# A change to a kernel

A Trainium2 kernel in raw Bass. Each change is traced through the code before it is run; then its result is given, and at the end why.

## The inputs

From the reference program:

~~~python
D_MODEL = 1024
BATCH = 1
SEQ = 256
DEPTH = 1
N_BRANCH = 4
BRANCH_W = D_MODEL // 4
HEAD_DIM = 64
POOL_WINDOWS = (2, 4, 8, 16)
POOL_GROUP = BRANCH_W // len(POOL_WINDOWS)
FOX_HEADS = BRANCH_W // HEAD_DIM
DSA_HEADS = BRANCH_W // HEAD_DIM
IDX_HEADS = 4
IDX_DIM = 64
DSA_TOPK = 256
CONV_W = 31
CONV_CH = BRANCH_W
N_GROUPS = 4
EXPERTS_PER_GROUP = 4
N_EXPERTS = N_GROUPS * EXPERTS_PER_GROUP
TOP_K_INNER = 2
D_FF_EXPERT = D_MODEL // 2
Q_BLOCK = 128
LN_EPS = 1e-5
NEG_INF = -1e30
DEEPNORM_ALPHA = (2.0 * DEPTH) ** 0.25
DEEPNORM_BETA = (8.0 * DEPTH) ** -0.25
SPLIT_SIZES = (
    BRANCH_W,
    FOX_HEADS * HEAD_DIM,
    FOX_HEADS * HEAD_DIM,
    FOX_HEADS * HEAD_DIM,
    FOX_HEADS,
    DSA_HEADS * HEAD_DIM,
    HEAD_DIM,
    HEAD_DIM,
    IDX_HEADS * IDX_DIM,
    IDX_DIM,
    IDX_HEADS,
    2 * CONV_CH,
    N_BRANCH * D_MODEL,
)
P_TOTAL = sum(SPLIT_SIZES)
kernel_name = "hybrid_pool_fox_dsa_conv_hmoe_deepnorm"
def setup_inputs(seed: int = 0) -> dict:
    key = jax.random.key(seed)
    ks = jax.random.split(key, 32)
    L, D = DEPTH, D_MODEL
    f32 = jnp.float32
    nrm = lambda k, shape, s: (jax.random.normal(k, shape, f32) * s)
    return {
        "x": nrm(ks[0], (BATCH, SEQ, D), 1.0),
        "ln_in_g": 1.0 + nrm(ks[1], (D,), 0.05),
        "ln_in_b": nrm(ks[2], (D,), 0.05),
        "w_in": nrm(ks[3], (L, D, P_TOTAL), D ** -0.5),
        "b_forget": 3.0 + nrm(ks[4], (L, FOX_HEADS), 0.5),
        "b_gate": nrm(ks[5], (L, N_BRANCH * D), 0.1),
        "pool_w": nrm(ks[6], (L, len(POOL_WINDOWS), POOL_GROUP, POOL_GROUP), POOL_GROUP ** -0.5),
        "pool_scale": 1.0 + nrm(ks[7], (L, BRANCH_W), 0.1),
        "conv_dw": nrm(ks[8], (L, CONV_W, CONV_CH), CONV_W ** -0.5),
        "conv_b": nrm(ks[9], (L, CONV_CH), 0.02),
        "conv_ln_g": 1.0 + nrm(ks[10], (L, CONV_CH), 0.05),
        "conv_ln_b": nrm(ks[11], (L, CONV_CH), 0.05),
        "w_branch": nrm(ks[12], (L, N_BRANCH, BRANCH_W, D), BRANCH_W ** -0.5),
        "w_out": nrm(ks[13], (L, D, D), D ** -0.5 * DEEPNORM_BETA),
        "ln1_g": 1.0 + nrm(ks[14], (L, D), 0.05),
        "ln1_b": nrm(ks[15], (L, D), 0.05),
        "router_g": nrm(ks[16], (L, D, N_GROUPS), D ** -0.5),
        "router_g_b": nrm(ks[17], (L, N_GROUPS), 0.01),
        "router_e": nrm(ks[18], (L, D, N_EXPERTS), D ** -0.5),
        "router_e_b": nrm(ks[19], (L, N_EXPERTS), 0.01),
        "expert_w_gate": nrm(ks[20], (L, N_EXPERTS, D, D_FF_EXPERT), D ** -0.5),
        "expert_w_up": nrm(ks[21], (L, N_EXPERTS, D, D_FF_EXPERT), D ** -0.5),
        "expert_w_down": nrm(ks[22], (L, N_EXPERTS, D_FF_EXPERT, D), D_FF_EXPERT ** -0.5 * DEEPNORM_BETA),
        "ln2_g": 1.0 + nrm(ks[23], (L, D), 0.05),
        "ln2_b": nrm(ks[24], (L, D), 0.05),
    }
def setup_inputs(seed=0):
    import zlib
    import numpy as np
    out = dict(_drawn_inputs(seed))
    spreads = {}
    factors = {'b_forget': 37.096,
     'b_gate': 3.403,
     'conv_b': 5.38,
     'conv_ln_g': 3.383,
     'conv_ln_b': 5.323,
     'router_g_b': 24.32,
     'router_e_b': 24.201}
    for name, (base, spread) in spreads.items():
        noise = np.random.default_rng([zlib.crc32(name.encode()), seed]).standard_normal(out[name].shape)
        drawn = base * np.exp(spread * noise) if base else spread * noise
        out[name] = __import__('jax').numpy.asarray(drawn.astype(out[name].dtype))
    for name, factor in factors.items():
        out[name] = (out[name] * factor).astype(out[name].dtype)
    return out
~~~

## The kernel

This version passes the check below. Parts that the changes do not touch are left out, as marked.

~~~python
import concourse.bass as bass
from concourse import mybir
from contextlib import ExitStack
def hybrid_trunk_kernel(nc: bass.Bass, a: dict, out: bass.AP):
    F32 = mybir.dt.float32
    I32 = mybir.dt.int32
    ALU = mybir.AluOpType
    ACT = mybir.ActivationFunctionType
    AX = mybir.AxisListType
    P = 128
    T, D = a["x"].shape[1], a["x"].shape[2]
    TB = T // P
    KC = D // P
# ... lines 14 to 21 left out
    NG = a["router_g"].shape[2]
    NE = a["router_e"].shape[2]
# ... lines 24 to 36 left out
    ALPHA = 2.0 ** 0.25
# ... lines 38 to 54 left out
    vec_src, ROW, at = [], {}, 0
# ... lines 56 to 64 left out
        ROW[name] = at
        vec_src.append((at, src))
        at += src.shape[0]
    NROW = at
    NIN = 2 * KC
    ctx = ExitStack()
    with ctx:
        def sb(name, shape, dt=F32):
            return ctx.enter_context(nc.sbuf_tensor(name, shape, dt))
        def sem(name):
            return ctx.enter_context(nc.semaphore(name))
        SLOTS = 6
        RING = 8
        with ExitStack() as rooms:
            rounded = [rooms.enter_context(nc.sbuf_tensor(f"rounded{i}", [P, KC * HALF], mybir.dt.float32r))
# ... lines 80 to 85 left out
        def early(part, shape, rows=P):
            n = 1
            for d in shape:
                n *= d
            at = place[part]
            place[part] += n
            assert place[part] <= (1 if part == 0 else 2) * KC * HALF
            v = (xflat if part == 3 else gflat)[0:rows, at:at + n]
            if len(shape) == 2:
                v = v.rearrange("p (a b) -> p a b", b=shape[1])
            if len(shape) == 3:
                v = v.rearrange("p (a b c) -> p a b c", b=shape[1], c=shape[2])
            return v
        hT = sb("hT", [P, KC, T])
        lnp = sb("lnp", [P, 2, D])
        work = sb("work", [P, TB, D])
        ln1p = sb("ln1p", [P, 2, D])
        hn = sb("hn", [P, TB, D])
        vrows = early(0, [P], NROW)
        NGATE = NB * KC
        grows = early(0, [P], NGATE)
        vcol = sb("vcol", [P, NROW + NGATE])
        ident = sb("ident", [P, P])
        tri = sb("tri", [P, 3 * P])
        lflat = ln1p[:, :, :].rearrange("p a n -> p (a n)")
        causal = lflat[:, 0:T]
        dist = lflat[:, T:2 * T]
        disti = early(0, [T]).bitcast(I32)
        rcnt = early(3, [2, T])
        slot_no = sb("slot_no", [P, CAP])
        desc4 = sb("desc4", [P, NG])
# ... lines 117 to 122 stand in the diff
        dqT = early(3, [2, T])
        dkT = early(3, [T])
        fqT = early(0, [2, T])
        fkT = early(1, [2, T])
        fv = early(1, [TB, BW])
        misc = sb("misc", [P, TB, DH + 2 * NH])
        wflat = work[:, :, :].rearrange("p a n -> p (a n)")
        poolv, *pooled = [wflat[:, i * 2 * (PADP + T):(i + 1) * 2 * (PADP + T)]
                          .rearrange("p (c t) -> p c t", c=2) for i in range(3)]
        glu = early(3, [2, T])
        hpad = early(3, [2, PADC + T])
        convy = early(3, [2, T])
        poolT = early(3, [2, T])
        convT = hT[:, 2 * (NB - 1):2 * NB, :]
        fs = sb("fs", [P, 6, TB, NH])
        lsb = early(0, [TB, NH, P])
        cq = sb("cq", [P, TB, NH])
        fbias0 = early(1, [NH, P])
        fbias1 = early(1, [NH, T])
        rel = early(0, [NH, T])
        score = [sb(f"score{b}", [P, (b + 1) * P]) for b in range(TB)]
        top8 = sb("top8", [P, 8])
        logit = [lflat[:, 2 * T:D].rearrange("p (h k) -> p h k", h=NH), early(3, [NH, T])]
        alibi = lflat[:, D:2 * D].rearrange("p (h k) -> p h k", h=NH)
        probT = early(3, [2, NH * P])
# ... lines 148 to 160 stand in the diff
        silu_g = early(2, [DFF])
        assert place[2] <= KC * HALF
        moe_r = rounded[RING + 1]
        moe_at = [0]
        def moe_rounded(n):
            moe_at[0] += n
            return moe_r[:, moe_at[0] - n:moe_at[0]]
        disp = moe_rounded(TB * 4 * CAP).rearrange("p (t e s) -> p t e s", t=TB, e=4)
        comb = moe_rounded(2 * TB * P).rearrange("p (i n) -> p i n", i=2)
        yhi = moe_rounded(D)
        ylo = moe_rounded(D)
        place[2] = KC * HALF + moe_at[0]
        hexp = early(2, [DFF])
        hexT = early(2, [FC * P])
        MERGED_IN = (2, 3, 0, 7)
        h1lo = rounded[RING + 2][:, 0:TB * D].rearrange("p (t n) -> p t n", t=TB)
        h1hi = rounded[RING + 2][:, TB * D:2 * TB * D].rearrange("p (t n) -> p t n", t=TB)
        def by_rows(t):
            return work[:, t, :].rearrange("p (j q i) -> p j i q", i=4, q=P)
        def part_rows(part, t):
            return part[:, t, :].rearrange("p (j i q) -> p j i q", i=4, q=P)
        npass_f = sb("npass_f", [P, 8])
        npass_i = sb("npass_i", [P, 1], I32)
        acc = hn
        bank = ctx.enter_context(nc.psum_tensor("bank", [P, 8, HALF], F32))
# ... lines 186 to 191 left out
        s_small = sem("small_params_loaded")
        s_slot = [sem(f"slot{i}_loaded") for i in range(RING)]
        s_lnp = sem("ln_params_loaded")
# ... lines 195 to 234 left out
        s_lg = sem("logits_ready")
# ... lines 236 to 249 left out
        s_cbr = sem("convolution_branch_ready")
        s_up = sem("branch_projected")
        s_mixp = sem("branch_gated")
        s_mix = sem("branch_merged")
# ... lines 254 to 268 stand in the diff
        s_rank = sem("ranks_in_psum")
        s_tot = sem("expert_totals_in_psum")
        s_tab = sem("tables_ready")
# ... lines 272 to 278 stand in the diff
        m_xga = sem("first_or_third_gathered_chunks_out")
        m_xgd = sem("second_or_fourth_gathered_chunks_out")
        m_g0 = sem("expert_gate_first_chunks_used")
        m_g = sem("expert_gate_in_psum")
# ... lines 283 to 294 left out
        m_ylo = sem("expert_output_rest_rounded")
        m_c = sem("combined_in_psum")
        m_acc = sem("residual_sum_begun_or_added_to")
        s_dch = sem("vector_chain")
# ... lines 299 to 356 left out
        def _(sp):
            for t in range(TB):
                sp.dma_start(work[:, t, :], x_v[:, t, :]).then_inc(s_x[t], 16)
# ... lines 360 to 395 left out
            sp.dma_start(ln1p[:, 0, :], a["ln1_g"][0].partition_broadcast(P)).then_inc(s_lnp, 16)
            sp.dma_start(ln1p[:, 1, :], a["ln1_b"][0].partition_broadcast(P)).then_inc(s_lnp, 16)
# ... lines 398 to 403 left out
            def load_pairs(body, half, first):
                for n in range(first, BODY * 6):
                    before, bpart = divmod(n - RING + BODY * 6, 6)
                    sp.wait_ge(PART_USED[bpart], body * BODY + before - BODY + 1)
                    load_part(sp, half * BODY * 6 + n)
            load_pairs(0, 0, RING)
            load_pairs(1, 1, 0)
            sp.wait_ge(s_np, 1)
            npass = sp.value_load(npass_i[0:1, 0:1], min_val=1, max_val=PASSES)
            with sp.If(npass > 1):
# ... lines 414 to 420 stand in the diff
            sp.dma_start(out_v[:, 0, 0:HALF], work[:, 0, 0:HALF]).then_inc(s_out, 16)
            sp.wait_ge(s_fin, 3)
            sp.dma_start(out_v[:, 1, 0:HALF], work[:, 1, 0:HALF]).then_inc(s_out, 16)
            sp.wait_ge(s_out, 16 * 4)
        @block.gpsimd
        def _(pool):
            n = [0]
            def link(ins):
                n[0] += 1
                ins.then_inc(s_pch, 1)
                pool.wait_ge(s_pch, n[0])
            link(pool.memset(ident[:, :], 0.0))
            pool.affine_select(out=ident[:, :], in_=ident[:, :], compare_op=ALU.not_equal, fill=1.0, base=0,
# ... lines 434 to 442 left out
            link(pool.memset(tri[:, :], 1.0))
            link(pool.affine_select(out=tri[:, :], in_=tri[:, :], compare_op=ALU.is_ge, fill=0.0,
                                    base=-P, pattern=[[1, 3 * P]], channel_multiplier=-1))
            link(pool.iota(disti[:, :], [[1, T]], base=1, channel_multiplier=0))
            for g, w in enumerate(WINDOWS):
# ... lines 448 to 452 left out
            link(pool.iota(disti[:, 0:NG], [[-1, NG]], base=NG, channel_multiplier=0))
            link(pool.tensor_copy(desc4[:, :], disti[:, 0:NG]))
            pool.memset(hpad[:, :, 0:PADC], 0.0).then_inc(s_const, 1)
            def affine(t, dst, lnp, done):
                link(pool.tensor_tensor(dst[:, t, :], work[:, t, :], lnp[:, 0, :], ALU.mult))
                pool.tensor_tensor(dst[:, t, :], dst[:, t, :], lnp[:, 1, :], ALU.add).then_inc(done, 1)
            pw = a["pool_w"][0]
            for g in range(4):
                pool.dma_start(poolw[DH * (g % 2):DH * (g % 2) + DH, g // 2, :], pw[g]).then_inc(s_small, 16)
            pool.dma_start(rbias[:, 0:NG], a["router_g_b"][0].partition_broadcast(P)).then_inc(s_small, 16)
            pool.dma_start(rbias[:, NG:NG + NE], a["router_e_b"][0].partition_broadcast(P)).then_inc(s_small, 16)
# ... lines 464 to 469 stand in the diff
                affine(t, hn, lnp, s_hn)
            pool.wait_ge(s_xT, TB)
            pool.wait_ge(s_hn, TB)
# ... lines 473 to 475 left out
            for name in ("s_val", "s_conv"):
                for q in range(4):
                    c = slice(q * QUARTER, (q + 1) * QUARTER)
# ... lines 479 to 491 stand in the diff
            def root(t):
                nln[0] += 1
                act.wait_ge(s_var, nln[0])
                act.activation(mv[:, t, 3:4], mv[:, t, 2:3], ACT.Sqrt).then_inc(s_std, 1)
            def turned_rows(t, turned, bk, gain, bias, done, k0=0):
                act.wait_ge(turned, t + 1)
                for k in range(k0, k0 + KC // 2):
                    c = k - k0
                    last = act.activation(hT[:, k, t * P:(t + 1) * P],
                                          bank[:, bk + 2 * t + k0 // (KC // 2), c * P:(c + 1) * P],
                                          ACT.Identity, bias=vcol[:, ROW[bias] + k:ROW[bias] + k + 1],
                                          scale=vcol[:, ROW[gain] + k:ROW[gain] + k + 1])
                last.then_inc(done, 1)
# ... lines 505 to 510 left out
            for t in range(TB):
                turned_rows(t, s_xT, 0, "ln_in_g", "ln_in_b", s_hTa)
            loaded(act, "s_idx")
            act.dma_start(lnp[:, 0, :], a["ln_in_g"].partition_broadcast(P)).then_inc(s_lnp, 16)
            act.dma_start(lnp[:, 1, :], a["ln_in_b"].partition_broadcast(P)).then_inc(s_lnp, 16)
# ... lines 516 to 526 left out
            act.activation(iqT[:, :, :], u, ACT.Copy).then_inc(s_uout["iq"], 1)
# ... lines 528 to 534 left out
            act.activation(hT_part[0], hT[:, :, :], ACT.Copy).then_inc(s_hThi, 1)
# ... lines 536 to 545 left out
            act.activation(misc[:, :, :], u[:, :, 0:DH + 2 * NH], ACT.Copy).then_inc(s_uout["misc"], 1)
            relu(0)
            act.wait_ge(s_ls, 1)
            act.activation(fs[:, 2], fs[:, 1], ACT.Exp, scale=-1.0).then_inc(s_lsa, 1)
            u = unit("dq")
            act.activation(dqT[:, :, :], u, ACT.Copy, scale=SCALE).then_inc(s_uout["dq"], 1)
# ... lines 552 to 566 left out
            act.activation(fqT[:, :, :], u, ACT.Copy, scale=SCALE).then_inc(s_uout["fq"], 1)
            u = unit("fk")
            act.activation(fkT[:, :, :], u, ACT.Copy).then_inc(s_uout["fk"], 1)
            unit_rounded("s_conv", 6)
            u = unit("fv")
            act.activation(fv[:, :, :], u, ACT.Copy).then_inc(s_uout["fv"], 1)
            def exps(i):
                b = i % TB
                n = (b + 1) * P
                act.wait_ge(s_lg, i + 1)
                for hh in range(NH):
                    last = act.activation(logit[b][:, hh, 0:n], logit[b][:, hh, 0:n], ACT.Exp,
                                          bias=smx[:, i // TB, b, 0, hh:hh + 1],
# ... lines 580 to 582 left out
            def turned(kc):
# ... lines 584 to 589 left out
                act.activation(probT[:, kc, :], bank[:, 6, :], ACT.Copy).then_inc(s_pTo, 1)
            def branch(i):
                act.wait_ge(s_pv, 2 * (i + 1))
                act.wait_ge(s_hn, TB)
                act.activation(br_part[0][:, 1 + i], bank[:, 7, :].rearrange("p (j t) -> p j t", j=2),
                               ACT.Copy).then_inc(s_att, 1)
# ... lines 596 to 612 left out
            act.activation(poolv[:, :, PADP:PADP + T], u, ACT.Copy).then_inc(s_uout["pool"], 1)
# ... lines 614 to 657 left out
            act.activation(br_part[0][:, 0], poolT, ACT.Copy).then_inc(s_poolo, 1)
# ... lines 659 to 673 left out
            for c in range(2):
                last = act.activation(convT[:, c, :], bank[:, 7, c * T:(c + 1) * T], ACT.Silu,
                                      bias=vcol[:, ROW["conv_ln_b"] + c:ROW["conv_ln_b"] + c + 1],
                                      scale=vcol[:, ROW["conv_ln_g"] + c:ROW["conv_ln_g"] + c + 1])
# ... lines 678 to 680 left out
            act.wait_ge(s_lg, 2 * TB)
# ... lines 682 to 685 left out
            def merged_rounded(c):
                act.wait_ge(s_mix, c + 1)
                act.activation(merged_part(c, 0), gated(c)[:, 0, :], ACT.Copy).then_inc(s_mTo, 1)
            def w_out_rounded(q):
                for j in range(2):
                    c = slice(q * QUARTER, (q + 1) * QUARTER)
                    loaded(act, f"wo{j}")
                    act.activation(rounded[WO_PART[j][0]][:, c], ring[:, SLOT[f"wo{j}"], c], ACT.Copy)\
                        .then_inc(s_wohi, 1)
            for c in range(KC):
                merged_rounded(c)
# ... lines 697 to 717 stand in the diff
            gathered(1).then_inc(m_xgd, 1)
            act.wait_ge(s_np, 1)
            npass = act.value_load(npass_i[0:1, 0:1], min_val=1, max_val=PASSES)
            with act.Fori(0, act.snap(npass * (PAIRS // BODY))) as body:
                for j in range(BODY):
# ... lines 723 to 730 left out
                    act.activation(hexT[:, :], bank[:, 4, :], ACT.Copy).then_inc(m_hTo, 1)
                    act.wait_ge(m_y0, it + 1)
                    act.activation(yhi[:, 0:HALF], bank[:, 5, :], ACT.Copy).then_inc(m_yhi, 1)
# ... lines 734 to 737 left out
                    act.activation(yhi[:, HALF:D], bank[:, 6, :], ACT.Copy).then_inc(m_yhi, 1)
            root(0)
            root(1)
            for t in range(TB):
                act.wait_ge(s_fin, 2 * t + 2)
                act.dma_start(out_v[:, t, HALF:D], work[:, t, HALF:D]).then_inc(s_out, 16)
        @block.tensor
        def _(pe):
# ... lines 746 to 751 left out
            pe.transpose(bank[:, 4, 0:NIN], vrows[0:NIN, :], ident[0:NIN, 0:NIN]).then_inc(s_vT, 1)
            def turn_rows(ready, bk, done):
                for t in range(TB):
                    pe.wait_ge(ready, t + 1)
                    for k in range(KC):
                        c = k % (KC // 2)
                        last = pe.transpose(bank[:, bk + 2 * t + k // (KC // 2), c * P:(c + 1) * P],
                                            work[:, t, k * P:(k + 1) * P], ident[:, :])
                    last.then_inc(done, 1)
# ... lines 761 to 841 left out
            pe.transpose(bank[:, 7, NROW:NROW + NGATE], grows[:, :], ident[0:NGATE, 0:NGATE]).then_inc(s_vT, 1)
# ... lines 843 to 860 left out
            pe.wait_ge(s_lg, 1)
# ... lines 862 to 924 left out
            pe.wait_ge(s_lg, 2)
# ... lines 926 to 931 left out
            pe.wait_ge(s_lg, 3)
# ... lines 933 to 935 left out
            turn(3, 0)
            gate(5, 0)
            turn(3, 1)
# ... lines 939 to 945 stand in the diff
                last = pe.matmul(bank[r, 2 + g % 2, (g // 2) * T:(g // 2 + 1) * T], poolw[r, g // 2, :],
                                 pooled[0][r, g // 2, PADP:PADP + T], start=True, stop=True)
            last.then_inc(s_poolmm, 1)
# ... lines 949 to 952 left out
            for t in range(TB):
                for c in range(2):
                    last = pe.transpose(bank[:, 6, t * T + c * P:t * T + (c + 1) * P],
# ... lines 956 to 961 stand in the diff
                for t in range(TB):
                    last = pe.transpose(bank[:, 7, c * T + t * P:c * T + (t + 1) * P],
                                        glu[:, t, c * P:(c + 1) * P], ident[:, :])
# ... lines 965 to 968 left out
            def up(c):
# ... lines 970 to 974 left out
                if c >= 2:
                    pe.wait_ge(s_mixp, c - 1)
# ... lines 977 to 994 left out
            def out_part(c, t):
                for j in range(2):
                    w = [rounded_slot(i) for i in WO_PART[j]]
                    pe.wait_ge(s_mTlo, c + 1)
                    pe.wait_ge(s_wolo, c // 2 * 2 + j + 1)
                    for mpart, wpart in PRODUCTS:
                        last = pe.matmul(bank[:, 4 + 2 * t + j, :], merged_part(c, mpart)[:, t * P:(t + 1) * P],
                                         w[wpart][:, c, :], start=(c == 0 and mpart == wpart),
                                         stop=(c == KC - 1 and mpart == 1))
                    if c == KC - 1:
                        last.then_inc(s_o, 1)
                if (c, t) == (3, 1):
# ... lines 1007 to 1032 stand in the diff
            o = bank[:, 1, 0:TB * NE]
            pe.matmul(o[:, 0:TB * NE], tri[:, P:2 * P], mask.rearrange("p t e -> p (t e)"),
                      start=True, stop=False)
            pe.matmul(o[:, NE:2 * NE], tri[:, 2 * P:3 * P], mask[:, 0, :], start=False, stop=True)\
                .then_inc(s_rank, 1)
            pe.matmul(bank[:, 7, 0:NE], tri[:, 2 * P:3 * P], mask[:, 0, :], start=True, stop=False)
            pe.matmul(bank[:, 7, 0:NE], tri[:, 2 * P:3 * P], mask[:, 1, :], start=False, stop=True)\
                .then_inc(s_tot, 1)
            def gather(b):
                for k in (2 * b, 2 * b + 1):
                    for t in range(TB):
                        for part in (h1hi, h1lo):
                            last = pe.matmul(bank[:, 2 + b % 2, (k % 2) * 2 * P:(k % 2 + 1) * 2 * P],
                                             part[:, t, k * P:(k + 1) * P],
                                             disp[:, t].rearrange("p e s -> p (e s)"),
                                             start=(t == 0 and part is h1hi), stop=(t == TB - 1 and part is h1lo))
                last.then_inc(m_xg, 1)
            def merge(before, half):
                for t in range(TB):
                    for part in (yhi, ylo):
                        last = pe.matmul(bank[:, MERGED_IN[2 * half + t], :], comb[:, before % 2, t * P:(t + 1) * P],
                                         part[:, half * HALF:(half + 1) * HALF], start=(part is yhi),
                                         stop=(part is ylo))
                    last.then_inc(m_c, 1)
            pe.wait_ge(m_disp, 1)
            pe.wait_ge(s_h1hi, TB)
# ... lines 1059 to 1063 left out
            with pe.Fori(0, pe.snap(npass * (PAIRS // BODY))) as body:
                for j in range(BODY):
# ... lines 1066 to 1074 left out
                    pe.wait_ge(m_acc, it * 4 + 2)
                    for part in range(4):
                        if part == 1:
                            if j % 2 == 0:
                                pe.wait_ge(m_xga, group * 2 + 1)
                                gather(2)
                                pe.wait_ge(m_xgd, group * 2 + 1)
                                gather(3)
                            pe.wait_ge(m_wcur, it + 1)
                            for t in range(TB):
                                pe.transpose(bank[:, 7, t * P:(t + 1) * P], own[:, t].rearrange("p e s -> p (e s)"),
                                             ident[:, :])
# ... lines 1087 to 1093 left out
                        for k in range(FC):
                            if part < 2 and k % 2 == 0:
                                pe.wait_ge((m_xga, m_xgd)[k // 2], group * 2 + 1 + part)
                            for e in range(2):
                                c = P * (j % 2) + CAP * e
                                last = pe.matmul(bank[CAP * e:CAP * e + CAP, part // 2, :],
                                                 xg[:, FC * h + k, c:c + CAP],
                                                 w[:, e, k * HALF:(k + 1) * HALF],
# ... lines 1102 to 1108 stand in the diff
                    hexp_rows = hexp[:, :].rearrange("p (j q i) -> p j i q", i=2, q=P)
                    for f in range(FC):
                        last = pe.transpose(bank[:, 4, f * P:(f + 1) * P], hexp_rows[:, f // 2, f % 2, :],
                                            ident[:, :])
                    last.then_inc(m_hT, 1)
                    pe.wait_ge(m_silu, it + 1)
                    pe.wait_ge(m_ylo, it * 2 + 2)
                    merge(j + 1, 1)
                    def down(half, part):
                        w = weights(4 + part)
                        for f in (2 * part, 2 * part + 1):
                            for e in range(2):
                                last = pe.matmul(bank[CAP * e:CAP * e + CAP, 5 + half, :],
                                                 hexT[:, f * P + CAP * e:f * P + CAP * e + CAP],
                                                 w[:, e, f % 2 * D + half * HALF:f % 2 * D + (half + 1) * HALF],
# ... lines 1124 to 1129 left out
                    if j % 2:
                        pe.wait_ge(m_disp, group + 2)
                        pe.wait_ge(m_acc, it * 4 + 4)
# ... lines 1133 to 1136 left out
            pe.wait_ge(m_acc, pairs * 4 + 2)
            pe.wait_ge(m_xga, pairs + 1)
            pe.wait_ge(m_xgd, pairs + 1)
            for half in range(2):
                pe.wait_ge(m_ylo, pairs * 2 + half + 1)
                merge(BODY + 1, half)
        @block.vector
        def _(dve):
# ... lines 1145 to 1149 left out
            def link(ins):
                dve.wait_ge(s_dch, chain(ins))
# ... lines 1152 to 1154 left out
            def row_var(t, parts):
                link(dve.bn_aggr(mv[:, t, 0:2], stats[:, t, 0:parts, :]))
                dve.tensor_scalar(mv[:, t, 2:3], mv[:, t, 1:2], EPS, None, ALU.add).then_inc(s_var, 1)
# ... lines 1158 to 1168 left out
            def normalise(t, src, dst):
                return dve.tensor_scalar(dst, src, mv[:, t, 0:1], mv[:, t, 4:5], ALU.subtract, ALU.mult)
# ... lines 1171 to 1173 left out
            for t in range(TB):
                inverse_std(t)
                normalise(t, work[:, t, :], work[:, t, :]).then_inc(s_z, 1)
            dve.wait_ge(s_vT, 1)
            dve.tensor_copy(vcol[:, 0:NIN], bank[:, 4, 0:NIN]).then_inc(s_vcol, 1)
            dve.wait_ge(s_vcol, 1)
            def turned_rows(t, turned, bk, gain, bias, done):
                dve.wait_ge(turned, t + 1)
                for k in range(KC // 2, KC):
                    c = k - KC // 2
                    last = dve.tensor_scalar(hT[:, k, t * P:(t + 1) * P],
                                             bank[:, bk + 2 * t + 1, c * P:(c + 1) * P],
                                             vcol[:, ROW[gain] + k:ROW[gain] + k + 1],
                                             vcol[:, ROW[bias] + k:ROW[bias] + k + 1], ALU.mult, ALU.add)
                last.then_inc(done, 1)
# ... lines 1189 to 1191 left out
            dve.tensor_tensor(hT_part[1], hT[:, :, :], hT_part[0], ALU.subtract).then_inc(s_hTlo, 1)
# ... lines 1193 to 1205 left out
            dve.tensor_scalar(fs[:, 3], fs[:, 2], 1.0, None, ALU.add).then_inc(s_ls, 1)
# ... lines 1207 to 1245 left out
            dve.tensor_copy(vcol[:, NIN:NROW + NGATE], bank[:, 7, NIN:NROW + NGATE]).then_inc(s_vcol, 1)
# ... lines 1247 to 1251 left out
            dve.scalar_tensor_tensor(out=fbias1[:, :, :], in0=pair_bank(0), scalar=-1.0,
                                     in1=causal[:, :].unsqueeze(1).broadcast_to([P, NH, T]),
                                     op0=ALU.mult, op1=ALU.add).then_inc(s_cumo, 1)
            dve.wait_ge(s_cumo, 1)
            def negmax(i):
                b = i % TB
                dve.tensor_reduce(smx[:, i // TB, b, 0, :], logit[b][:, :, :], AX.X, ALU.max,
                                  negate=True).then_inc(s_lg, 1)
# ... lines 1260 to 1321 left out
            dve.tensor_tensor(hpad[:, :, PADC:PADC + T], bank[:, 3, :].rearrange("p (c t) -> p c t", c=2),
                              glu[:, :, :], ALU.mult).then_inc(s_uout["conva"], 1)
# ... lines 1324 to 1346 left out
            for g, w in enumerate(WINDOWS):
                dst = pooled[g % 2]
                j0 = g // 2
                link(dve.tensor_tensor(dst[:, j0:2, PADP:], src[:, j0:2, PADP:],
                                       src[:, j0:2, PADP - w // 2:PADP + T - w // 2], ALU.add))
                r = slice(DH * (g % 2), DH * (g % 2) + DH)
                link(dve.tensor_tensor(pmean[r, g // 2, :], dst[r, g // 2, PADP:], rcnt[r, g // 2, :], ALU.mult))
# ... lines 1354 to 1362 left out
            split_branch(0, poolT)
# ... lines 1364 to 1368 left out
            for t in range(TB):
                last = normalise(t, bank[:, 6, t * T:(t + 1) * T], glu[:, t, :])
            last.then_inc(s_cz, 1)
            def branch_weights_rest(dq, q):
                c = slice(q * QUARTER, (q + 1) * QUARTER)
# ... lines 1374 to 1381 stand in the diff
                c = slice(q * QUARTER, (q + 1) * QUARTER)
                dve.wait_ge(s_wohi, 2 * q + j + 1)
                dve.tensor_tensor(rounded[SLOT[f"wo{j}"]][:, c], ring[:, SLOT[f"wo{j}"], c],
                                  rounded[WO_PART[j][0]][:, c], ALU.subtract).then_inc(s_wolo, 1)
# ... lines 1386 to 1389 left out
            for c in range(KC):
# ... lines 1391 to 1395 left out
                dve.tensor_tensor(g, bank[:, at:at + 2, :].rearrange("p a (n t) -> p (a n) t", n=2), g,
                                  ALU.mult).then_inc(s_mixp, 1)
                if c:
                    merged_rest(c - 1)
                dve.wait_ge(s_mixp, c + 1)
                link(dve.tensor_tensor(g[:, 0:2], g[:, 0:2], g[:, 2:4], ALU.add))
                dve.tensor_tensor(g[:, 0], g[:, 0], g[:, 1], ALU.add).then_inc(s_mix, 1)
# ... lines 1403 to 1408 left out
            for q in (2, 3):
                for j in range(2):
                    out_weights_rest(j, q)
# ... lines 1412 to 1440 stand in the diff
            order = desc4[:, :].unsqueeze(1).broadcast_to([P, rows, EPG])
            def first_max(v, val, hot, s):
                link(dve.tensor_reduce(val, v, AX.X, ALU.max))
                link(dve.tensor_tensor(s, v, val.unsqueeze(2).broadcast_to([P, rows, EPG]), ALU.is_equal))
                link(dve.tensor_tensor(s, s, order, ALU.mult))
                link(dve.tensor_reduce(rv[:, 2, :], s, AX.X, ALU.max))
                link(dve.tensor_tensor(hot, s, rv[:, 2, :].unsqueeze(2).broadcast_to([P, rows, EPG]),
                                       ALU.is_equal))
            quads = [rq[:, i, :].rearrange("p (r j) -> p r j", j=EPG) for i in range(5)]
            v1 = lg.rearrange("p t (r j) -> p (t r) j", j=EPG)
# ... lines 1451 to 1454 left out
            link(dve.scalar_tensor_tensor(out=v2, in0=hot1, scalar=TAKEN, in1=v1, op0=ALU.mult, op1=ALU.add))
            first_max(v2, rv[:, 1, :], hot2, s4)
            hotg4 = hot1.rearrange("p (t r) j -> p t r j", t=TB)[:, :, 0, :].unsqueeze(3)\
                .broadcast_to([P, TB, NG, EPG])
            link(dve.tensor_tensor(chosen, hot1, hot2, ALU.add))
            dve.tensor_tensor(R[12].rearrange("p t (g j) -> p t g j", g=NG), hotg4, by_group(chosen),
                              ALU.mult).then_inc(s_mask, 1)
            top = rv[:, :, :].rearrange("p i (t r) -> p i t r", t=TB)
            link(dve.tensor_tensor(R[7][:, :, 0:NG], lg[:, :, 0:NG],
                                   top[:, 0, :, 0:1].broadcast_to([P, TB, NG]), ALU.subtract))
            dve.tensor_tensor(R[7][:, :, NG:NG + NR], top[:, 1], top[:, 0], ALU.subtract).then_inc(s_re, 1)
# ... lines 1466 to 1470 left out
            def dispatch(group):
# ... lines 1472 to 1475 left out
                last.then_inc(m_disp, 1)
# ... lines 1477 to 1497 left out
            link(dve.tensor_reduce(R[10][:, :, 0], R[8][:, :, 0:NG], AX.X, ALU.add))
            link(dve.tensor_scalar(R[10][:, :, 1:NR], e2, 1.0, None, ALU.add))
            link(dve.reciprocal(R[10][:, :, 0:NR], R[10][:, :, 0:NR]))
            link(dve.tensor_tensor(R[9][:, :, 0:NG], R[10][:, :, 1:NR],
                                   R[10][:, :, 0:1].broadcast_to([P, TB, NG]), ALU.mult))
            link(dve.tensor_tensor(R[9][:, :, NG:2 * NG], R[9][:, :, 0:NG], e2, ALU.mult))
            for hot, c in ((hot1, 0), (hot2, NG)):
                link(dve.tensor_tensor(by_group(hot), by_group(hot), R[9][:, :, c:c + NG].unsqueeze(3)
                                       .broadcast_to([P, TB, NG, EPG]), ALU.mult))
            link(dve.tensor_tensor(by_group(hot1), by_group(hot1), by_group(hot2), ALU.add))
            link(dve.tensor_tensor(R[13].rearrange("p t (g j) -> p t g j", g=NG), hotg4, by_group(hot1),
                                   ALU.mult))
# ... lines 1510 to 1517 left out
            dve.memset(wpair[:, PASSES * PAIRS], 0.0)
            for q in range(1, PASSES):
                pass_ranks(q)
# ... lines 1521 to 1528 stand in the diff
                return dve.tensor_tensor(o, o, bank[:, MERGED_IN[i], :], ALU.add)
            dve.wait_ge(s_np, 1)
            npass = dve.value_load(npass_i[0:1, 0:1], min_val=1, max_val=PASSES)
            with dve.Fori(0, dve.snap(npass * (PAIRS // BODY))) as body:
                for j in range(BODY):
# ... lines 1534 to 1539 left out
                    dve.tensor_copy(comb[:, j % 2, :], bank[:, 7, 0:TB * P])
# ... lines 1541 to 1543 left out
                        dispatch(group + 1)
                    dve.wait_ge(m_cTo, it + 1)
                    dve.wait_ge(m_u, it + 1)
                    dve.wait_ge(m_silu, it + 1)
# ... lines 1548 to 1553 stand in the diff
                    dve.wait_ge(m_wcur, it + 1)
                    pair_weights(it + 1)
                    for half in range(2):
                        dve.wait_ge(m_yhi, it * 2 + half + 1)
                        c = slice(half * HALF, (half + 1) * HALF)
                        dve.tensor_tensor(ylo[:, c], bank[:, 5 + half, :], yhi[:, c], ALU.subtract)\
                            .then_inc(m_ylo, 1)
                        if j % 2 and half == 0:
# ... lines 1562 to 1564 left out
            dve.wait_ge(m_acc, pairs * 4 + 2)
            dve.wait_ge(s_lnp, 96)
            for i in range(4):
                half, t = divmod(i, 2)
                dve.wait_ge(m_c, pairs * 4 + i + 1)
                link(merged(i))
                half_stats(t, acc[:, t, half * HALF:(half + 1) * HALF], half)
                if half:
                    row_var(t, 2)
            def scaled(t, c):
                link(dve.scalar_tensor_tensor(out=work[:, t, c], in0=acc[:, t, c], scalar=mv[:, t, 0:1],
                                              in1=ln1p[:, 0, c], op0=ALU.subtract, op1=ALU.mult))
                dve.scalar_tensor_tensor(out=work[:, t, c], in0=work[:, t, c], scalar=mv[:, t, 4:5],
                                         in1=ln1p[:, 1, c], op0=ALU.mult, op1=ALU.add).then_inc(s_fin, 1)
# ... lines 1579 to 1602 left out
~~~

## The check

Each version is built for the chip and then run in the instruction-level simulator with its race detector on. The run must end, and the outputs must be finite and agree with the reference within bounds. A version can fail by a data race, a semaphore race, a deadlock, NaN or inf, wrong values, a read of memory that it has not written, or a refusal by the build. The simulator fills memory that was never written with NaN and refuses most reads of bytes that still belong to an earlier tile.

## Change 1, to the kernel above

~~~diff
--- before.py
+++ after.py
@@ -117,6 +117,9 @@
         bforget = sb("bforget", [P, NH])
         rbias = sb("rbias", [P, NG + NE])
         rw = sb("rw", [P, KC, NG + NE])
+        rsum = sb("rsum", [P, 2, NG + NE])
+        rterm = sb("rterm", [P, 2, NG + NE])
+        gx = sb("gx", [P, 2, KC])
         poolw = sb("poolw", [P, 2, DH])
         iqT = early(0, [2, T])
         ikT = early(0, [T])
@@ -148,13 +151,14 @@
         smx = sb("smx", [P, 2, TB, 3, NH])
         stats = sb("stats", [P, TB, 2, 6])
         mv = sb("mv", [P, TB, 6])
-        lgT = early(2, [T])
+        lgq = early(2, [TB, NG + NE])
         lg = early(2, [TB, NG + NE])
         xg = early(2, [KC, 2 * P])
         rt = early(2, [16, TB, NE])
         rq = early(2, [5, TB * (NG + NE)])
         rv = early(2, [3, TB * (NG + 1)])
         rankp = early(2, [PASSES * GROUPS + 1, TB, 4])
+        yT = xg
         wpair = early(2, [PASSES * PAIRS + 1, TB, 2])
         wcur = early(2, [TB, 2])
         wslot = early(2, [1])
@@ -254,15 +258,17 @@
         s_mTo = sem("merged_rounded")
         s_ohalf = sem("first_half_of_w_out_used")
         s_o = sem("output_projected")
-        s_y1 = sem("residual_added")
+        s_rsum = sem("router_columns_summed")
+        s_rones = sem("router_sums_spread_in_psum")
+        s_rterm = sem("router_terms_ready")
+        s_y1 = sem("residual_half_added")
+        s_yT = sem("residual_half_turned")
+        s_yTo = sem("residual_half_turned_out")
+        s_nmr = sem("layer1_scale_and_shift_ready")
+        s_rt = sem("router_products_in_psum")
         s_z1 = sem("layer1_normalised")
-        s_zT = sem("layer1_turned")
-        s_h1Ta = sem("layer1_turned_by_scalar")
-        s_h1Td = sem("layer1_turned_by_vector")
-        s_h1 = sem("layer1_output_ready")
-        s_rtT = sem("router_logits_by_channel_in_psum")
-        s_rtTo = sem("router_logits_by_channel_out")
-        s_rt = sem("router_logits_in_psum")
+        s_acc = sem("scaled_layer1_output_ready")
+        s_lnA = sem("layer1_params_scaled")
         s_re = sem("router_exp_argument")
         s_rex = sem("router_exp_done")
         s_mask = sem("expert_mask_ready")
@@ -272,7 +278,6 @@
         s_np = sem("passes_known")
         s_h1hi = sem("layer1_output_rounded")
         s_h1lo = sem("layer1_output_rest_rounded")
-        m_zero = sem("first_merge_operands_cleared")
         m_disp = sem("dispatch_ready")
         m_wcur = sem("pair_weights_copied")
         m_xg = sem("tokens_gathered")
@@ -414,7 +419,7 @@
                 with sp.Fori(1, npass) as again:
                     for half in range(2):
                         load_pairs(sp.snap(again * 2 + half), half, 0)
-            sp.wait_ge(s_h1, TB)
+            sp.wait_ge(s_acc, TB)
             sp.dma_start(ln1p[:, 0, :], a["ln2_g"][0].partition_broadcast(P)).then_inc(s_lnp, 16)
             sp.dma_start(ln1p[:, 1, :], a["ln2_b"][0].partition_broadcast(P)).then_inc(s_lnp, 16)
             sp.wait_ge(s_fin, 1)
@@ -464,6 +469,9 @@
             pool.dma_start(rw[:, :, 0:NG], a["router_g"][0].rearrange("(k p) n -> p k n", p=P)).then_inc(s_small, 16)
             pool.dma_start(rw[:, :, NG:NG + NE], a["router_e"][0].rearrange("(k p) n -> p k n", p=P))\
                 .then_inc(s_small, 16)
+            for i, name in enumerate(("ln1_g", "ln1_b")):
+                pool.dma_start(gx[:, i, :].rearrange("p (h i) -> p h i", h=2),
+                               a[name][0].rearrange("(h p i) -> p h i", p=P, i=4)).then_inc(s_small, 16)
             pool.wait_ge(s_lnp, 32)
             for t in range(TB):
                 pool.wait_ge(s_z, t + 1)
@@ -479,13 +487,13 @@
                     pool.wait_ge(s_whi[name], q + 1)
                     pool.tensor_tensor(rounded[SLOT[name]][:, c], ring[:, SLOT[name], c],
                                        rounded[ROUNDED_AT[name]][:, c], ALU.subtract).then_inc(s_wlo[name], 1)
-            pool.wait_ge(s_lnp, 64)
+            pool.wait_ge(m_disp, 1)
+            pool.memset(comb[:, 1, :].bitcast(F32), 0.0).then_inc(m_acc, 2)
+            pool.memset(moe_r[:, moe_at[0] - 2 * D:moe_at[0]].bitcast(F32), 0.0).then_inc(m_ylo, 2)
+            pool.wait_ge(s_lnA, 1)
             for t in range(TB):
-                pool.wait_ge(s_zT, t + 1)
-                affine(t, work, ln1p, s_h1)
-            pool.wait_ge(m_disp, 1)
-            pool.memset(comb[:, 1, :].bitcast(F32), 0.0).then_inc(m_zero, 1)
-            pool.memset(moe_r[:, moe_at[0] - 2 * D:moe_at[0]].bitcast(F32), 0.0).then_inc(m_ylo, 2)
+                pool.wait_ge(s_z1, t + 1)
+                affine(t, acc, ln1p, s_acc)
         @block.scalar
         def _(act):
             nln = [0]
@@ -697,21 +705,35 @@
                 if 3 <= c < 7:
                     act.wait_ge(*USED["wb0"])
                     w_out_rounded(c - 3)
+            act.wait_ge(s_lnp, 64)
+            act.activation(lflat, lflat, ACT.Copy, scale=ALPHA).then_inc(s_lnA, 1)
+            def turned_out(t, half):
+                act.wait_ge(s_yT, 2 * t + half + 1)
+                act.activation(yT[:, 4 * half:4 * half + 4, t * P:(t + 1) * P],
+                               bank[:, 2 * t + half, :].rearrange("p (k t) -> p k t", t=P), ACT.Copy)\
+                    .then_inc(s_yTo, 1)
+            def layer1(t):
+                act.wait_ge(s_nmr, t + 1)
+                act.wait_ge(s_yTo, 2 * t + 2)
+                act.activation(work[:, t, :], work[:, t, :], ACT.Identity, bias=mv[:, t, 5:6], scale=mv[:, t, 4:5])\
+                    .then_inc(s_z1, 1)
+                act.wait_ge(s_z1, t + 1)
+                act.activation(part_rows(h1hi, t), by_rows(t), ACT.Copy).then_inc(s_h1hi, 1)
+            turned_out(0, 0)
+            turned_out(0, 1)
             root(0)
-            turned_rows(0, s_zT, 0, "ln1_g", "ln1_b", s_h1Ta)
+            layer1(0)
+            turned_out(1, 0)
+            turned_out(1, 1)
             root(1)
-            turned_rows(0, s_zT, 0, "ln1_g", "ln1_b", s_h1Ta, KC // 2)
-            turned_rows(1, s_zT, 0, "ln1_g", "ln1_b", s_h1Ta)
-            for t in range(TB):
-                act.wait_ge(s_h1, t + 1)
-                act.activation(part_rows(h1hi, t), by_rows(t), ACT.Copy).then_inc(s_h1hi, 1)
-            for t in range(TB):
-                act.activation(acc[:, t, :], work[:, t, :], ACT.Copy, scale=ALPHA).then_inc(m_acc, 1)
+            layer1(1)
             act.wait_ge(s_re, 1)
             act.activation(rt[:, 8, :, 0:2 * NG + 1], rt[:, 7, :, 0:2 * NG + 1], ACT.Exp).then_inc(s_rex, 1)
             def gathered(b):
-                return act.activation(xg[:, 2 * b:2 * b + 2, :].rearrange("p k s -> p (k s)"),
-                                      bank[:, 2 + b % 2, :], ACT.Copy)
+                for k in (2 * b, 2 * b + 1):
+                    last = act.activation(xg[:, k, :], bank[:, 2 + b % 2, (k % 2) * 2 * P:(k % 2 + 1) * 2 * P],
+                                          ACT.Identity, bias=gx[:, 1, k:k + 1], scale=gx[:, 0, k:k + 1])
+                return last
             act.wait_ge(m_xg, 1)
             gathered(0).then_inc(m_xga, 1)
             act.wait_ge(m_xg, 2)
@@ -939,7 +961,7 @@
             gate(5, 1)
             weigh(3, dsa_v)
             pe.wait_ge(s_poolin, 1)
-            pe.wait_ge(s_small, 16 * 8)
+            pe.wait_ge(s_small, 16 * 10)
             pe.wait_ge(s_uout["conva"], 1)
             for g in range(4):
                 r = slice(DH * (g % 2), DH * (g % 2) + DH)
@@ -956,6 +978,10 @@
                                         convy[:, c, t * P:(t + 1) * P], ident[:, :])
             last.then_inc(s_cT, 1)
             gate(7, 0)
+            pe.wait_ge(s_rsum, 1)
+            pe.wait_ge(s_lg, 4)
+            pe.matmul(bank[:, 5, 0:2 * (NG + NE)], tri[:, 2 * P:3 * P], rsum[:, :, :].rearrange("p a n -> p (a n)"),
+                      start=True, stop=True).then_inc(s_rones, 1)
             pe.wait_ge(s_cz, 1)
             pe.wait_ge(s_brlo, 2)
             for c in range(2):
@@ -1007,26 +1033,36 @@
                     last.then_inc(s_ohalf, 1)
             for c in range(KC):
                 up(c)
+            pe.wait_ge(s_rterm, 1)
             for c in range(4):
                 for t in range(TB):
                     out_part(c, t)
-            for t in range(TB):
-                for c in range(4, KC):
-                    out_part(c, t)
-            turn_rows(s_z1, 0, s_zT)
-            for t in range(TB):
-                pe.wait_ge(s_h1Ta, t + 2)
-                if t:
-                    pe.wait_ge(s_h1Td, 1)
+            def turn_half(t, half):
+                pe.wait_ge(s_y1, 2 * t + half + 1)
+                for k in range(4 * half, 4 * half + 4):
+                    last = pe.transpose(bank[:, 2 * t + half, k % 4 * P:(k % 4 + 1) * P],
+                                        work[:, t, k * P:(k + 1) * P], ident[:, :])
+                last.then_inc(s_yT, 1)
+            def route(t):
                 for k in range(KC):
-                    last = pe.matmul(bank[0:NG + NE, 4 + t, 0:P], rw[:, k, :], hT[:, k, t * P:(t + 1) * P],
+                    if k % 4 == 0:
+                        pe.wait_ge(s_yTo, 2 * t + k // 4 + 1)
+                    last = pe.matmul(bank[:, 4, t * 32:t * 32 + NG + NE], yT[:, k, t * P:(t + 1) * P], rw[:, k, :],
                                      start=(k == 0), stop=(k == KC - 1))
-                last.then_inc(s_rtT, 1)
-            for t in range(TB):
-                pe.wait_ge(s_rtTo, t + 1)
-                last = pe.transpose(bank[:, 6, t * 32:t * 32 + NG + NE], lgT[0:NG + NE, t * P:(t + 1) * P],
-                                    ident[0:NG + NE, 0:NG + NE])
-            last.then_inc(s_rt, 1)
+                last.then_inc(s_rt, 1)
+            for c in range(4, KC):
+                out_part(c, 0)
+            for c in range(4, 6):
+                out_part(c, 1)
+            pe.wait_ge(s_mixp, KC)
+            turn_half(0, 0)
+            turn_half(0, 1)
+            for c in range(6, KC):
+                out_part(c, 1)
+            turn_half(1, 0)
+            route(0)
+            turn_half(1, 1)
+            route(1)
             stay_warm(7, 24)
             pe.wait_ge(s_mask, 1)
             mask = rt[:, 12, :, :]
@@ -1102,7 +1138,6 @@
                                                  start=(h == 0 and k == 0), stop=(h == 1 and k == FC - 1))
                         last.then_inc(PART_USED[part], 1)
                     pe.wait_ge(m_cTo, it + 1)
-                    pe.wait_ge(m_zero, 1)
                     pe.wait_ge(m_ylo, it * 2 + 1)
                     merge(j + 1, 0)
                     pe.wait_ge(m_h, it + 1)
@@ -1374,8 +1409,19 @@
                 dve.wait_ge(s_wbhi, (NB - 1) * dq + q + 1)
                 dve.tensor_tensor(rounded[SLOT[f"wb{dq}"]][:, c], ring[:, SLOT[f"wb{dq}"], c],
                                   rounded[WB_PART[dq][0]][:, c], ALU.subtract).then_inc(s_wblo[dq], 1)
+            g1, b1 = (vcol[:, ROW[n]:ROW[n] + KC].unsqueeze(2).broadcast_to([P, KC, NG + NE]) for n in ("ln1_g", "ln1_b"))
+            rb1 = poolT[:, :, :].rearrange("p c t -> p (c t)")[:, 0:KC * (NG + NE)].rearrange("p (k n) -> p k n", k=KC)
+            dve.wait_ge(s_small, 16 * 10)
+            link(dve.tensor_tensor(rb1, rw[:, :, :], b1, ALU.mult))
+            link(dve.tensor_tensor(rw[:, :, :], rw[:, :, :], g1, ALU.mult))
+            dve.tensor_reduce(rsum[:, 0, :], rw[:, :, :].rearrange("p k n -> p n k"), AX.X, ALU.add)
+            dve.tensor_reduce(rsum[:, 1, :], rb1.rearrange("p k n -> p n k"), AX.X, ALU.add).then_inc(s_rsum, 1)
             for q in range(NB - 1):
                 branch_weights_rest(0, q)
+            dve.wait_ge(s_rones, 1)
+            dve.tensor_copy(rterm[:, 0, :], bank[:, 5, 0:NG + NE])
+            dve.tensor_tensor(rterm[:, 1, :], bank[:, 5, NG + NE:2 * (NG + NE)], rbias[:, :], ALU.add)\
+                .then_inc(s_rterm, 1)
             for q in range(2):
                 branch_weights_rest(1, q)
             def out_weights_rest(j, q):
@@ -1412,29 +1458,33 @@
             def residual(t, j):
                 dve.wait_ge(s_o, 2 * t + j + 1)
                 c = slice(j * HALF, (j + 1) * HALF)
-                link(dve.scalar_tensor_tensor(out=work[:, t, c], in0=hn[:, t, c], scalar=ALPHA,
-                                              in1=bank[:, 4 + 2 * t + j, :], op0=ALU.mult, op1=ALU.add))
+                dve.scalar_tensor_tensor(out=work[:, t, c], in0=hn[:, t, c], scalar=ALPHA,
+                                         in1=bank[:, 4 + 2 * t + j, :], op0=ALU.mult, op1=ALU.add)\
+                    .then_inc(s_y1, 1)
+            dve.wait_ge(s_rterm, 1)
             for t in range(TB):
+                residual(t, 0)
+                residual(t, 1)
                 for j in range(2):
-                    residual(t, j)
+                    dve.wait_ge(s_y1, 2 * t + j + 1)
                     half_stats(t, work[:, t, j * HALF:(j + 1) * HALF], j)
                 row_var(t, 2)
                 inverse_std(t)
-                normalise(t, work[:, t, :], work[:, t, :]).then_inc(s_z1, 1)
-            turned_rows(1, s_zT, 0, "ln1_g", "ln1_b", s_h1Td)
-            for t in range(TB):
-                dve.wait_ge(s_rtT, t + 1)
-                dve.tensor_copy(lgT[0:NG + NE, t * P:(t + 1) * P], bank[0:NG + NE, 4 + t, 0:P]).then_inc(s_rtTo, 1)
+                dve.scalar_tensor_tensor(out=mv[:, t, 5:6], in0=mv[:, t, 0:1], scalar=-1.0, in1=mv[:, t, 4:5],
+                                         op0=ALU.mult, op1=ALU.mult).then_inc(s_nmr, 1)
+                dve.wait_ge(s_nmr, t + 1)
+                link(dve.scalar_tensor_tensor(out=lgq[:, t, :], in0=rterm[:, 0, :], scalar=mv[:, t, 5:6],
+                                              in1=rterm[:, 1, :], op0=ALU.mult, op1=ALU.add))
             def layer1_rest(t):
                 dve.wait_ge(s_h1hi, t + 1)
                 dve.tensor_tensor(part_rows(h1lo, t), by_rows(t), part_rows(h1hi, t), ALU.subtract)\
                     .then_inc(s_h1lo, 1)
-            dve.wait_ge(s_rtT, TB)
             layer1_rest(0)
-            dve.wait_ge(s_rt, 1)
+            for t in range(TB):
+                dve.wait_ge(s_rt, t + 1)
+                link(dve.scalar_tensor_tensor(out=lg[:, t, :], in0=bank[:, 4, t * 32:t * 32 + NG + NE],
+                                              scalar=mv[:, t, 4:5], in1=lgq[:, t, :], op0=ALU.mult, op1=ALU.add))
             R = [rt[:, i] for i in range(16)]
-            link(dve.tensor_tensor(lg, bank[:, 6, 0:TB * 32].rearrange("p (t n) -> p t n", t=TB)[:, :, 0:NG + NE],
-                                   rbias[:, :].unsqueeze(1).broadcast_to([P, TB, NG + NE]), ALU.add))
             assert NG == EPG
             NR = NG + 1
             rows = TB * NR
@@ -1521,8 +1571,10 @@
                 last = pass_weights(q)
             link(last)
             def gathered(b):
-                dve.tensor_copy(xg[:, 2 * b:2 * b + 2, :].rearrange("p k s -> p (k s)"), bank[:, 3, :])\
-                    .then_inc(m_xgd, 1)
+                for k in (2 * b, 2 * b + 1):
+                    last = dve.tensor_scalar(xg[:, k, :], bank[:, 3, (k % 2) * 2 * P:(k % 2 + 1) * 2 * P],
+                                             gx[:, 0, k:k + 1], gx[:, 1, k:k + 1], ALU.mult, ALU.add)
+                last.then_inc(m_xgd, 1)
             def merged(i):
                 half, t = divmod(i, 2)
                 o = acc[:, t, half * HALF:(half + 1) * HALF]
@@ -1548,6 +1600,7 @@
                     dve.scalar_tensor_tensor(out=hexp[:, :], in0=silu_g[:, :], scalar=wslot[:, 0:1],
                                              in1=bank[:, 1, :], op0=ALU.mult, op1=ALU.mult).then_inc(m_h, 1)
                     dve.wait_ge(m_acc, it * 4 + 2)
+                    dve.wait_ge(s_acc, TB)
                     for i in range(4):
                         dve.wait_ge(m_c, it * 4 + i + 1)
                         merged(i).then_inc(m_acc, 1)
~~~

### Trace

1. The hunks, in order.
- New SBUF tensors `rsum`, `rterm` [P,2,20] and `gx` [P,2,8].
- `lgT` (256 floats) becomes `lgq` (40 floats); `yT = xg`.
- New semaphores `s_rsum`, `s_rones`, `s_rterm`, `s_yT`, `s_yTo`, `s_nmr`, `s_acc`, `s_lnA`; `m_zero` and `s_h1` go.
- SP: the ln2 load into `ln1p` waits on `s_acc`.
- GpSimd: two more `s_small` DMAs into `gx`.
- GpSimd tail: memsets first, the `comb` memset raising `m_acc` by 2; then `affine` into `acc`.
- ScalarE: scales `lflat` by ALPHA, copies banks 0-3 into `yT`, normalises `work` in place; `gathered` applies `gx`.
- PE: `s_small` 160; a ones-matmul into bank 5; `turn_half`, `route` into bank 4; `m_zero` wait removed.
- VectorE: folds ln1 into `rw`, forms `rsum`, `rterm`, `lgq`, `lg`; `gathered` with `gx`; waits `s_acc` before `merged`.

2. `s_small`. Four pool weights, two `rbias`, two `rw`, two `gx` make ten DMAs, 160, and both printed waits ask for 160. The `gx` DMA is fp32 to fp32 with runs of 4 elements. Its layout `(h p i)` gives channel h·512+4p+i at index k = 4h+i. `by_rows` puts channel j·512+4q+i at chunk 4j+i, row q. The two agree.

3. `rb1` over `poolT`. The vector engine reads `poolT` in `split_branch(0, poolT)` earlier in its own order and now overwrites floats 0..159. Lines 1364-1368 between them are left out. `rw` is scaled in place after a `link`, so both reduces see finished data. The first reduce carries no increment, but the vector queue is strict FIFO and `s_rsum` rides on the second.

4. Bank 5 matmul. `tri` is filled by `base=-P`, `channel_multiplier=-1`, so the predicate is j−128−p ≥ 0. For j ≥ 256 it holds for every p ≤ 127, so `tri[:, 2P:3P]` is all ones. The output is 40 columns. PE waits `s_rsum` 1, which VectorE raises after `s_cz`; no cycle arises, since `s_cT` is raised before that wait. PE's `pe.wait_ge(s_rterm, 1)` keeps `out_part` off bank 5 until the reads finish. Whether `up(c)` touches bank 5 is in lines left out.

5. `turn_half`. Banks 0..3, after `pe.wait_ge(s_mixp, KC)`, which covers the vector reads of the branch projections. Each waits `s_y1` 1, 2, 3, 4, raised by `residual`. `s_o` reaches 2 after `out_part(7, 0)`, before `turn_half(0,0)`, and 4 after `out_part(7, 1)`, before `turn_half(1,0)`. No cycle.

6. `layer1(t)` overwrites `work[:, t]`. The PE transposes are covered by `s_yTo` 2t+2, itself behind `s_yT`; the statistics are covered by `s_nmr` t+1. ScalarE `root(0)` waits `s_var`, raised after `s_y1` 2, and `turned_out(0, ·)` before it needs only `s_yT` 2. That chain runs through.

7. Bank 4 in `route`. `route(0)` writes bank 4, which `residual(0,0)` read; its `s_yTo` 1 follows `s_yT` 1, which follows `s_y1` 1. Ordered. The question is what happens between `route(1)` and the vector read of `route(0)`'s result.
- PE order: `route(0)` ends with `last.then_inc(s_rt, 1)` (value 1). Then `turn_half(1, 1)` waits `s_y1` 4. Then `route(1)` waits `s_yTo` 3 at k=0 and `s_yTo` 4 at k=4 and writes `bank[:, 4, 32:52]` on all 128 partitions.
- VectorE: for t=0, `dve.wait_ge(s_rt, 1)`, then `scalar_tensor_tensor` reading `bank[:, 4, 0:20]` on all 128 partitions.
- What orders that read against `route(1)`'s eight matmuls? The read waits only for `s_rt` 1. `route(1)` waits on `s_yTo`, raised by ScalarE's `turned_out(1, ·)`, which depends on `s_yT` and `s_y1`; none of these follows the read. The read's `link` increments `s_dch`, which only VectorE waits on.
- From the other side, before the read VectorE has waited on `s_o` 4, `s_std`, `s_nmr` 2 and `s_h1hi` 1. `root(1)` on ScalarE comes after `turned_out(1,1)`, so `s_yTo` 4 is known, but that releases `route(1)`'s last matmuls; it does not show they are done.
- Both accesses lie in bank 4, same quadrants, columns 0..19 against 32..51. The Trainium skill, "PSUM — Partial Sum Buffer", states that two engines on one bank and quadrant at once collide even at disjoint columns, and that guarding must go by bank, not address.
- The earlier code put the two router products in banks 4 and 5 and read the packed bank 6 only after the single final `s_rt`. Here the read at `s_rt` 1 is unordered with a TensorE write to the same bank: a PSUM bank conflict. In time, k=4..7 of `route(1)` start right after `s_yTo` 4 while VectorE runs `inverse_std(1)`, two short ops and `layer1_rest(0)`, so overlap is also plausible.
- The data itself survives: `start=True` in `route(1)` clears written-bits over the bank, not values.

8. Arithmetic of the router. logits = rstd·(y·(g⊙W)) + (−mean·rstd)·Σg⊙W + Σb⊙W + rbias. `lgq` = `rterm[0]`·`mv[5]` + `rterm[1]`, and `lg` = bank·`mv[4]` + `lgq`. `rw` rows `(k p)` match `yT` chunks `k*P`. Each op takes one PSUM input. Correct.

9. `acc = hn`. GpSimd writes `acc[:, t]` after `s_z1` t+1, which follows `residual(t, ·)` reading `hn` through `s_nmr`. The value is z·(αg)+αb, as required. `affine` keeps its `link` between the two GpSimd ops. `merged` waits `s_acc` 2, and SP reloads `ln1p` only after `s_acc` 2. The scaling of `lflat` waits `s_lnp` 64, the count GpSimd used before.

10. `m_acc`. It still starts at 2, now from the `comb` memset. PE waits `it*4+2` at the loop head, ahead of `merge`, so the removed `m_zero` wait is replaced. `comb[:, 1]` is zeroed before `merge(1, 0)`.

11. `yT = xg`. `gathered(0)` overwrites `xg` after `m_xg` 1, raised by a matmul later than `route(1)`; matmuls complete in program order, so the reads of `yT` are done. `yT` is written on ScalarE before every read through `s_yTo`. Empty gather slots now hold the bias rather than zero; the weights that cancel them are in lines left out. Removed ScalarE waits on `s_h1` are replaced by `s_z1`. `place[2]` shrinks by 216 floats.

12. Weighing. The missing order in step 7 exists on every schedule: no semaphore joins the t=0 read of bank 4 and `route(1)`'s writes to that bank. It is met before the expert loop. The other spots either close or hang on unseen lines. The forecast is a data race on PSUM bank 4, with a pass only if conflicts are judged by bytes alone.

Verdict before the run: it fails with a data race (chance of passing: 25 in 100).

### Result

The version failed with a data race.

~~~text
PsumBankConflict: PSUM bank conflict (core 0): DVE READ(bank) and the earlier PE WRITE(bank) both use PSUM bank 4, partitions 0-31, and nothing orders them: the earlier instruction is PE instruction #1575 and engine DVE is only synchronized with PE instructions through #1567.
Prior Instruction I-2735 :  PE Matmult out=[dt.float32@bank_set+2080:[[4096, 128], [1, 20]]] in=[dt.float32@rw_set+140:[[160, 128], [1, 20]], dt.float32@gates_set+2000:[[8192, 128], [1, 128]]] start_tensor_calc=False stop_tensor_calc=True tile_size=(128, 128) tile_position=(0, 0)  update:S[router_products_in_psum]++1
Current Instruction I-3943 : DVE TensorScalarPtr wait:S[router_products_in_psum]>=1 out=[dt.float32@gates_set+40:[[8192, 128], [1, 20]]] in=[dt.float32@bank_set+2048:[[4096, 128], [1, 20]], dt.float32@mv_set+4:[[12, 128], [1, 1]], dt.float32@gates_set:[[8192, 128], [1, 20]]] op0=AluOpType.mult reverse0=False op1=AluOpType.add reverse1=False apply_transpose=False is_tensor_scalar_addr=False is_scalar_tensor_tensor=True is_tensor_tensor_scan=False negate_second_output=False  update:S[vector_chain]++1
~~~

## Trying a fix

Step 7 found it: PE #1575, the last matmul of `route(1)` at columns 32..51, meets the VectorE read of columns 0..19 in bank 4, synchronized only through #1567 by `s_rt` 1. The products need separate banks; `4 + t` keeps the early read.

~~~diff
--- before.py
+++ after.py
@@ -1048,5 +1048,5 @@
                     if k % 4 == 0:
                         pe.wait_ge(s_yTo, 2 * t + k // 4 + 1)
-                    last = pe.matmul(bank[:, 4, t * 32:t * 32 + NG + NE], yT[:, k, t * P:(t + 1) * P], rw[:, k, :],
+                    last = pe.matmul(bank[:, 4 + t, t * 32:t * 32 + NG + NE], yT[:, k, t * P:(t + 1) * P], rw[:, k, :],
                                      start=(k == 0), stop=(k == KC - 1))
                 last.then_inc(s_rt, 1)
@@ -1483,5 +1483,5 @@
             for t in range(TB):
                 dve.wait_ge(s_rt, t + 1)
-                link(dve.scalar_tensor_tensor(out=lg[:, t, :], in0=bank[:, 4, t * 32:t * 32 + NG + NE],
+                link(dve.scalar_tensor_tensor(out=lg[:, t, :], in0=bank[:, 4 + t, t * 32:t * 32 + NG + NE],
                                               scalar=mv[:, t, 4:5], in1=lgq[:, t, :], op0=ALU.mult, op1=ALU.add))
             R = [rt[:, i] for i in range(16)]
~~~

`route(1)` then writes bank 5 while VectorE reads bank 4. Bank 5 is free: `s_yTo` 3 follows `s_y1` 3, later than `residual(0, 1)`, and the `rterm` reads precede `s_rterm`. The read of bank 5 waits `s_rt` 2, and PE's later uses follow `s_mask`. No count or space changes. The risk left is a second fault further on, in the expert loop or in router rounding, that this conflict hid. Chance of passing: 84 in 100.

The patched version passed the check.

The run confirms that separate banks remove the conflict and that nothing hidden behind it fails; the patched version was not run on a chip. The patch cures the fault without a new wait and keeps the t=0 read at `s_rt` 1. It gives up only the shared bank. In the cause, "synchronized only through #1567 by `s_rt` 1" is false: `turn_half(1, 1)` and `route(1)` issue twelve instructions after the one that raises `s_rt` to 1, so #1567 lies beyond it, likely reached through `s_std`, in left-out lines.

## Why change 1 failed

The rule that decides the case is in the message and in the Trainium skill, "PSUM — Partial Sum Buffer": two engines on one bank and quadrant collide even at disjoint columns, so guarding goes by bank. Before the change the two router products went to banks `4 + t`, and the packed bank 6 was read after one final `s_rt`.

On a chip an overlap raises a collision error and likely corrupts the read; whether the timing overlaps there is not run.

The trace in hindsight. Step 7 decided it, naming the pair that the message reports. One clause of step 8 is false as written: the `lgq` op takes no PSUM input, since `rterm` and `mv` lie in SBUF; the ops take at most one, so the conclusion holds.

Steps 3, 4 and 11 rested on left-out lines: the `rb1` write over `poolT`, bank 5 before the ones-matmul and in `up(c)`, and the weights that cancel the bias in empty gather slots. Step 5 did too: the banks that `s_mixp` frees are chosen by `at`, which is set in left-out lines. The patched version changes none of these, so they are settled for the simulator check. Step 12's doubt about conflicts judged by bytes is settled: the check judges by bank. Step 7's overlap in time stays not run.

To carry over. When results that are released one at a time are packed into one PSUM bank, check that each read is ordered against every later matmul into that bank and quadrant, not only against the matmul that wrote its own columns.
